# A change to a kernel

A Trainium2 kernel in raw Bass. Each change is traced through the code before it is run; then its result is given, and at the end why.

## The inputs

From the reference program:

~~~python
D_MODEL = 1024
BATCH = 1
SEQ = 1024
DEPTH = 1
N_META = 16
WINDOW = 128
BLOCK = 128
PREFIX = BLOCK
PAD_FRONT = PREFIX - N_META
ATT_HEADS = 8
ATT_KV_HEADS = 2
ATT_HEAD_DIM = 64
ATT_GROUP = ATT_HEADS // ATT_KV_HEADS
ATT_Q = ATT_HEADS * ATT_HEAD_DIM
ATT_KV = ATT_KV_HEADS * ATT_HEAD_DIM
DN_HEADS = 4
DN_HEAD_DIM = 128
DN_W = DN_HEADS * DN_HEAD_DIM
DN_CHUNK = 64
CONV_WIDTH = 4
D_FF = -(-8 * D_MODEL // (3 * 256)) * 256
RMS_EPS = 1e-6
IN_SIZES = (ATT_Q, ATT_KV, ATT_KV, DN_W, DN_W, DN_W, DN_W, DN_HEADS, DN_HEADS, D_MODEL, D_MODEL)
IN_WIDTH = ATT_Q + 2 * ATT_KV + 4 * DN_W + 2 * DN_HEADS + 2 * D_MODEL
kernel_name = "hybrid_swa_sink_gated_deltanet_parallel"
_drawn_inputs = setup_inputs
def setup_inputs(seed: int = 0) -> dict:
    key = jax.random.key(seed)
    ks = jax.random.split(key, 20)
    f32 = jnp.float32
    nrm = lambda k, shape, scale: jax.random.normal(k, shape, f32) * scale
    gain = lambda k, shape: 1.0 + 0.02 * jax.random.normal(k, shape, f32)
    dt = jnp.exp(jax.random.uniform(ks[5], (DEPTH, DN_HEADS), f32, jnp.log(1e-3), jnp.log(1e-1)))
    return {
        "x": nrm(ks[0], (BATCH, SEQ, D_MODEL), 1.0),
        "meta_tokens": nrm(ks[1], (N_META, D_MODEL), 1.0),
        "w_in": nrm(ks[2], (DEPTH, D_MODEL, IN_WIDTH), D_MODEL ** -0.5),
        "b_in": nrm(ks[3], (DEPTH, IN_WIDTH), 0.02),
        "conv_w": nrm(ks[4], (DEPTH, CONV_WIDTH, 3 * DN_W), CONV_WIDTH ** -0.5),
        "a_log": jnp.log(jax.random.uniform(ks[6], (DEPTH, DN_HEADS), f32, 1.0, 16.0)),
        "dt_bias": dt + jnp.log(-jnp.expm1(-dt)),
        "dn_norm_w": gain(ks[7], (DEPTH, DN_HEAD_DIM)),
        "att_sinks": nrm(ks[8], (DEPTH, ATT_HEADS), 1.0),
        "w_att_out": nrm(ks[9], (DEPTH, ATT_Q, D_MODEL), ATT_Q ** -0.5),
        "w_dn_out": nrm(ks[10], (DEPTH, DN_W, D_MODEL), DN_W ** -0.5),
        "w_out": nrm(ks[11], (DEPTH, D_MODEL, D_MODEL), D_MODEL ** -0.5),
        "norm_mix_pre": gain(ks[12], (DEPTH, D_MODEL)),
        "norm_mix_post": gain(ks[13], (DEPTH, D_MODEL)),
        "norm_ffn_pre": gain(ks[14], (DEPTH, D_MODEL)),
        "norm_ffn_post": gain(ks[15], (DEPTH, D_MODEL)),
        "w_ffn_in": nrm(ks[16], (DEPTH, D_MODEL, 2 * D_FF), D_MODEL ** -0.5),
        "w_ffn_out": nrm(ks[17], (DEPTH, D_FF, D_MODEL), D_FF ** -0.5),
    }
def setup_inputs(seed=0):
    import zlib
    import numpy as np
    out = dict(_drawn_inputs(seed))
    spreads = {}
    factors = {'dn_norm_w': 3.496,
     'att_sinks': 8.0,
     'norm_mix_post': 3.344,
     'norm_ffn_pre': 3.471,
     'norm_ffn_post': 4.973}
    for name, (base, spread) in spreads.items():
        noise = np.random.default_rng([zlib.crc32(name.encode()), seed]).standard_normal(out[name].shape)
        drawn = base * np.exp(spread * noise) if base else spread * noise
        out[name] = __import__('jax').numpy.asarray(drawn.astype(out[name].dtype))
    for name, factor in factors.items():
        out[name] = (out[name] * factor).astype(out[name].dtype)
    return out
~~~

## The kernel

This version passes the check below. Parts that the changes do not touch are left out, as marked.

~~~python
import concourse.bass as bass
from concourse import mybir
import numpy as np
F32 = mybir.dt.float32
F32R = mybir.dt.float32r
ACT = mybir.ActivationFunctionType
ALU = mybir.AluOpType
AX = mybir.AxisListType
P = 128
D = 1024
KT = D // P
TOK = 1024
NT = TOK // P
META = 16
LW = META + TOK
HALF = 512
FF = 2816
EPS = 1e-6
NEG = -1.0e30
DH = 4
HD = 64
GRP = 4
# ... lines 23 to 25 left out
R_BIAS, R_BG, R_PRE, R_POST, R_FPRE, R_FPOST, R_DNW, R_CONV = 0, 22, 38, 46, 54, 62, 70, 71
NROWS = R_CONV + 48
# ... lines 28 to 47 left out
def filled(op, c):
    lane = lane_of(op)
    if isinstance(c, int):
# ... lines 51 to 58 left out
def build(nc, x, meta, w_in, b_in, conv_w, a_log, dt_bias, dn_norm_w, att_sinks, w_att, w_dn, w_out,
# ... lines 60 to 72 left out
    def region(start, size):
        cur = [start]
        def take(name, shape, dt=F32):
            n = 4 * int(np.prod(shape[1:]))
            t = at(name, shape, dt, cur[0])
            cur[0] += (n + 31) // 32 * 32
            assert cur[0] <= start + size, (name, cur[0] - start, size)
            return t
        return take
# ... lines 82 to 84 left out
    ident = keep("ident", [P, P])
# ... lines 86 to 92 left out
    params = keep("params", [P, P])
# ... lines 94 to 100 left out
    half = keep("minus_half", [P, 1])
# ... lines 102 to 106 left out
    small = keep("small", [P, 96])
# ... lines 108 to 111 left out
    R2 = R1 + 65536
    R3 = R2 + 32768
    end = nc.sbuf_usable_end
    assert end - R3 >= 12288, (end, R3, end - R3)
    take = region(R0, R1 - R0)
    h_hi = take("h_hi", [P, KT, LW], F32R)
    h_lo = take("h_lo", [P, KT, LW], F32R)
    take = region(R1, R2 - R1)
    aq = take("att_q", [P, GRP, TOK])
    ak = take("att_k", [P, P + TOK])
    av = take("att_v", [P, P + TOK])
    vtok = take("att_v_tokens", [P, NT + 1, P])
    gz = take("dn_gate", [P, DH, TOK])
    kwin = take("k_window", [P, 2, META + 2 * P])
    qblk = take("q_block", [P, 2, GRP, P])
    vwin = [take("v_window0", [P, 2, P])]
    vmeta = take("v_meta", [META, P])
# ... lines 129 to 138 stand in the diff
    cs = take("stored", [P, 2, LW])
    take = region(R3, end - R3)
    sqc = take("qk_squares", [P, 2, LW])
    take = region(R0, R1 - R0)
    qkv = take("qkv", [P, 2, 12, P])
    names = ["X1", "X2", "X3", "X4", "X5", "X6", "X7", "X8", "En", "Ninv", "TT0", "t1", "DT", "DL", "attT0",
             "vb0", "kd0", "Z", "vn", "o1", "op", "osq", "on", "S"]
    buf = {k: take("b_" + k, [P, DH, P]) for k in names}
    vwin.append(take("v_window1", [P, 2, P]))
    where = dict(Dn="X1", B="X1", DnT="X2", BT="X2", D2="X3", D8="X3", B2="X3", D2T="X4", B2T="X4", D4="X5",
                 B4="X5", D4T="X6", M1="X7", M3="X7", W1="X7", W3="X7", M2="X8", M4="X8", W2="X8")
    for k, v in where.items():
        buf[k] = buf[v]
    take = region(R3, end - R3)
    buf.update({k: take("b_" + k, [P, DH, P]) for k in ("TT1", "attT1", "vb1", "kd1")})
    take = region(R2, R3 - R2)
    ya = take("y_att", [P, GRP, TOK])
    yd = take("y_dn", [P, DH, TOK])
    take = region(R0, R1 - R0)
    y_hi = take("y_hi", [P, KT, TOK], F32R)
    y_lo = take("y_lo", [P, KT, TOK], F32R)
    take = region(R1, R2 - R1)
    m_hi = take("m_hi", [P, KT, TOK], F32R)
    m_lo = take("m_lo", [P, KT, TOK], F32R)
    take = region(R2, R3 - R2)
    gin = take("gates_in", [P, 2, 2, TOK])
    mt = take("merge_parts", [P, 2, TOK])
    take = region(R2, R3 - R2)
    oT = take("o_T", [P, KT, TOK])
    take = region(R3, end - R3)
# ... lines 169 to 171 left out
    take = region(R0, R1 - R0)
    xtok = take("x_tokens", [P, NT, D])
    take = region(R0, R1 - R0)
    f_hi = take("f_hi", [P, KT, TOK], F32R)
    f_lo = take("f_lo", [P, KT, TOK], F32R)
    take = region(R1, R2 - R1)
    u_hi = take("u_hi", [P, KT, TOK], F32R)
    u_lo = take("u_lo", [P, KT, TOK], F32R)
    take = region(R2, R3 - R2)
    facc = take("ffn_sum", [P, KT, TOK])
    take = region(R3, end - R3)
    sg = take("silu_gate", [P, TOK])
    up = take("hidden", [P, TOK])
    take = region(R0, R1 - R0)
    x2b = take("x2_back", [P, KT, TOK])
    otile = take("out_tile", [P, 4, D])
    ps = nc.alloc_psum_tensor("ps", [P, 8, HALF], F32)
# ... lines 189 to 195 left out
    x_in = [sem("x_in0"), sem("x_in1")]
    x_sum, x_rs, x_nrm, x_tr, x_wt, x_hi, x_lo = (sem("x_sum"), sem("x_rs"), sem("x_nrm"), sem("x_tr"), sem("x_wt"),
                                                  sem("x_hi"), sem("x_lo"))
    par_in, par_tr, par_ok, wd_in, wd_h, wd_l = (sem("par_in"), sem("par_tr"), sem("par_ok"), sem("wd_in"),
# ... lines 200 to 228 left out
    TR = nc.tensor.transpose
    MM = nc.tensor.matmul
    def wait(eng, s, value):
        if isinstance(value, int) and value <= 0:
            return
        eng.wait_ge(s, value)
    def settle(eng):
        eng.wait_ge(consts, 1)
    def steps(eng, first, last, body, peel=0):
        for n in range(first, first + peel):
            body(n, n // 2, n % 2)
        s = first + peel
        if s == last:
            return
        assert (last - s) % 2 == 0
        if last - s == 2:
            for n in (s, s + 1):
                body(n, n // 2, n % 2)
            return
        with eng.Fori(0, (last - s) // 2) as i:
            for u in (0, 1):
                body(i * 2 + (s + u), i + (s + u) // 2, (s + u) % 2)
# ... lines 251 to 255 left out
    def delta_bank(op):
        return ps[:, 5 + lane_of(op), :].rearrange("p (h c) -> p h c", h=DH)
    def banks(b, n=2):
        return ps[:, b:b + n, :].rearrange("p a b -> p (a b)")
    def split_hi(n1, m1, u1):
        wait(nc.scalar, raw_in[u1], (m1 + 1) * 48)
        wait(nc.scalar, mm_done, n1 - 1)
        nc.scalar.activation(whi[:, u1], raw[:, u1], ACT.Copy).then_inc(w_hi, 1)
    def split_lo(n1, m1, u1):
        wait(nc.vector, w_hi, n1 + 1)
# ... lines 266 to 268 left out
    def dense(n, m, u, hi, lo, c0, nk=KT, meta_cols=False, ks=None, bank=0):
        if ks is None:
            wait(nc.tensor, w_lo, n + 1)
            wait(nc.tensor, evac[u], m)
            ks = list(range(nk))
        last = None
        groups = [(4 * u + bank + b, c0 + b * HALF, HALF) for b in range(2)]
        if meta_cols:
            groups.append((4 * u + 2, 0, META))
        for b, c, w in groups:
            for k in ks:
                for i, (a, mv) in enumerate(((whi, hi), (whi, lo), (wlo, hi))):
                    last = MM(ps[:, b, 0:w], a[:, u, k, :], mv[:, k, c:c + w],
                              start=(k == ks[0] and i == 0), stop=(k == ks[-1] and i == 2))
        return last
    block = nc.Block()
# ... lines 285 to 292 stand in the diff
        for dst, cnt, src in ((GRP, 18, b_in[K0:DAB0]), (R_BG, 16, b_in[G0:G0 + 2048]), (R_PRE, 8, n_pre),
                              (R_POST, 8, n_post), (R_FPRE, 8, f_pre), (R_FPOST, 8, f_post), (R_DNW, 1, dn_norm_w),
                              (R_CONV, 48, conv_w.rearrange("k c -> (k c)"))):
            sp.dma_start(prow[dst:dst + cnt, :], src.rearrange("(t p) -> t p", p=P)).then_inc(par_in, 16)
        def load(n, m, u, pieces):
            wait(sp, w_lo, n - 1)
            for dst, src in pieces:
                sp.dma_start(dst, src).then_inc(raw_in[u], 48 // len(pieces))
        def w_cols(w, c):
            return w[:, bass.ds(c, P)].rearrange("(k p) c -> p k c", p=P)
        def kv_w(n, m, u):
            load(n, m, u, [(raw[:, u], w_cols(w_in, (n - N_KV) * P + K0))])
        def q_w2(n, m, u):
            j = n - N_Q
            wait(sp, w_lo, n - 1)
            for g in range(2):
                sp.dma_start(raw[:, u, :, g * HD:(g + 1) * HD],
                             w_in[:, bass.ds(j * HD + g * GRP * HD, HD)].rearrange("(k p) c -> p k c", p=P)
                             ).then_inc(raw_in[u], 16 + 16 * g)
        def dn_w(n, m, u):
            load(n, m, u, [(raw[:, u], w_cols(w_in, (n - N_DN) * P + DN0))])
        def g_w(n, m, u):
            load(n, m, u, [(raw[:, u], w_cols(w_in, (n - N_G) * P + G0))])
        def merge_w(n, m, u):
            wait(sp, w_lo, n - 1)
            c = (n - N_MERGE) * P
            for g in range(2):
                src = w_att[g * GRP * HD:(g + 1) * GRP * HD, bass.ds(c, P)].rearrange("(j p) c -> p j c", p=HD)
                sp.dma_start(raw[g * HD:(g + 1) * HD, u, 0:4, :], src).then_inc(raw_in[u], 16)
            sp.dma_start(raw[:, u, 4:8, :], w_dn[:, bass.ds(c, P)].rearrange("(k p) c -> p k c", p=P)
# ... lines 323 to 337 stand in the diff
        dn_w(N_DN + 1, N_DN // 2, 1)
        def store_qkv(j, parity):
            sp.wait_ge(silu_ok, j + 1)
            sp.dma_start(qkv_d[bass.ds(j, 1)].rearrange("a p c -> p (a c)"), cs[:, parity, :]).then_inc(stored[parity], 16)
        def dn_step(n, m, u):
            dn_w(n, m, u)
            store_qkv(n - 2 - N_DN, u)
        steps(sp, N_DN + 2, N_DZ, dn_step)
        def dz_w(n, m, u):
            load(n, m, u, [(raw[:, u], w_cols(w_in, (n - N_DZ) * P + DZ0))])
            if n < N_DZ + 2:
# ... lines 349 to 353 left out
        def g_step(n, m, u):
            if not (isinstance(n, int) and n >= N_MERGE):
# ... lines 356 to 359 left out
            sp.dma_start(gate_d[bass.ds(n - 2 - N_G, 1)].rearrange("a p c -> p (a c)"), cs[:, u, 0:TOK]
# ... lines 361 to 368 left out
        def chunk_load(c, m, u):
            if isinstance(c, int) and c == 2:
                sp.wait_ge(full[lane_of("dS")], filled("dS", 0))
            elif not (isinstance(c, int) and c == 1):
                wait(sp, full[lane_of("P1")], filled("P1", c - 2))
            sp.dma_start(qkv[:, u], qkv_d[:, :, bass.ds((c - 1) * P + META, P)].rearrange("t p c -> p t c")
                         ).then_inc(qkv_in[u], 16)
        steps(sp, 1, NT + 1, chunk_load, peel=2)
        def gates_load(n, m, u):
            if isinstance(n, int) and n < N_MERGE + 2:
# ... lines 379 to 383 left out
            for g in range(2):
                sp.dma_start(gin[:, u, g, :], gate_d[bass.ds(j + 8 * g, 1)].rearrange("a p c -> p (a c)")
# ... lines 386 to 397 left out
        def ffn_weights(n0, s0, sz):
# ... lines 399 to 401 left out
            def out_w2(n, m, u):
                load(n, m, u, [(raw[:, u, 0:sz, :],
                                w_fo[s0 * P:(s0 + sz) * P, bass.ds((n - n0 - 2 * sz) * P, P)]
# ... lines 405 to 422 left out
        def out_store(t, m, u):
            sp.wait_ge(ot_ok, t + 1)
            sp.dma_start(out[bass.ds(t * P, P), :], otile[:, u, :]).then_inc(out_st[u], 16)
# ... lines 426 to 429 left out
    def _(pool):
        g = nc.gpsimd
        g.memset(ones[:], 1.0)
        g.memset(half[:], -0.5)
        g.memset(small[:, 4:5], 1.0 / D)
# ... lines 435 to 437 left out
        g.memset(ident[:], 0.0)
# ... lines 439 to 444 left out
        g.affine_select(out=ident[:], in_=ident[:], compare_op=ALU.not_equal, fill=1.0, base=0,
# ... lines 446 to 452 left out
        b3 = blocks16[:].rearrange("p (b c) -> p b c", c=16)
        g.affine_select(out=b3, in_=b3, compare_op=ALU.is_ge, fill=0.0, base=0,
                        pattern=[[-16, 8], [0, 16]], channel_multiplier=1)
        g.drain()
        g.affine_select(out=b3, in_=b3, compare_op=ALU.is_ge, fill=0.0, base=15,
                        pattern=[[16, 8], [0, 16]], channel_multiplier=-1)
        g.affine_select(out=band[:, META:META + P], in_=band[:, META:META + P], compare_op=ALU.is_gt, fill=NEG,
                        base=0, pattern=[[1, P]], channel_multiplier=-1)
        g.affine_select(out=band[:, META + P:], in_=band[:, META + P:], compare_op=ALU.is_ge, fill=NEG,
                        base=0, pattern=[[-1, P]], channel_multiplier=1)
        g.drain()
# ... lines 464 to 487 stand in the diff
        def qk_square(j, m, u):
            pool.wait_ge(silu_ok, j + 1)
            if not (isinstance(j, int) and j < 2):
                pool.wait_ge(qk_sum, j - 1)
            g.tensor_tensor(sqc[:, u, :], cs[:, u, :], cs[:, u, :], ALU.mult).then_inc(qk_sq, 1)
        steps(pool, 0, 2 * DH, qk_square, peel=2)
        pool.wait_ge(dz_ok, DH)
        g.tensor_scalar(gz[:], gz[:], params[:, R_DNW:R_DNW + 1], None, ALU.mult).then_inc(gz_ok, 1)
        pool.wait_ge(norm_ok, 1)
        g.tensor_tensor(rr[:], rr[:], half[:].unsqueeze(2).to_broadcast([P, NT + 1, 8]), ALU.pow)
        g.drain()
        pool.wait_ge(cols_ok, 3)
        g.tensor_tensor(cols[:, :, 16:20], cols[:, :, 40:44], rr[:, :, 4:8], ALU.mult)
        g.tensor_scalar(cols[:, :, 32:36], rr[:, :, 0:4], float(P) ** -0.5, None, ALU.mult)
        g.drain()
        g.tensor_tensor(cols[:, :, 12:16], cols[:, :, 16:20], rr[:, :, 4:8], ALU.mult)
        g.tensor_tensor(cols[:, :, 36:40], cols[:, :, 32:36], cols[:, :, 32:36], ALU.mult)
        g.drain()
        g.tensor_scalar(cols[:, :, 12:16], cols[:, :, 12:16], -1.0, None, ALU.mult)
        g.drain()
        g.tensor_tensor(cols[:, :, 28:32], cols[:, :, 12:16], cols[:, :, 20:24], ALU.mult)
        g.drain()
        OF, OE = small[:, 44:48], small[:, 48:52]
        S2, S2S = ([scols[:, s, o:o + 4] for s in range(2)] for o in (12, 16))
        def front_cols(c, u):
            g.tensor_copy(fcols[:, u, :], cols[:, bass.ds(c, 1), 0:20].rearrange("p a c -> p (a c)")
                          ).then_inc(col_ok, 1)
        def scan_cols(c, u):
            g.tensor_copy(scols[:, u, :], cols[:, bass.ds(c, 1), 20:40].rearrange("p a c -> p (a c)"))
# ... lines 517 to 520 left out
        def plus_one(dst, src, c, signal, L=P):
            pool.wait_ge(free[lane_of(src)], filled(src, c))
            g.tensor_tensor(buf[dst][0:L, :, 0:L], buf[src][0:L, :, 0:L],
                            ident[0:L, 0:L].unsqueeze(1).to_broadcast([L, DH, L]), ALU.add).then_inc(signal, 1)
        def out_norm(c, u):
            pool.wait_ge(ored_ok, c)
            g.tensor_tensor(OE, OE, S2S[u], ALU.mult)
            g.drain()
            g.tensor_scalar(OE, OE, 1.0 / P, EPS, ALU.mult, ALU.add)
            g.drain()
            g.tensor_tensor(OE, OE, half[:].to_broadcast([P, 4]), ALU.pow)
            g.drain()
            g.tensor_tensor(OF, OE, S2[u], ALU.mult)
            g.drain()
            g.tensor_tensor(buf["on"][:], buf["op"][:], OF.unsqueeze(2).to_broadcast([P, DH, P]),
                            ALU.mult).then_inc(on_ok, 1)
        def windows(c, u, first=False):
            if not first:
                pool.wait_ge(s_full, att_filled("O1", c - 2))
            g.tensor_copy(kwin[:, u, META:], ak[:, bass.ds((c - 1) * P, 2 * P)])
            g.tensor_copy(vwin[u][:], vtok[:, bass.ds(c - 1, 2), :])
            g.tensor_copy(qblk[:, u], aq[:, :, bass.ds((c - 1) * P, P)]).then_inc(win_ok, 1)
        def probs(c, i):
            pool.wait_ge(rec_ok, (c - 1) * 4 + (i + 1))
            pb = prob[:, i % 2]
            g.tensor_tensor(pb, pb, small[:, 56 + 2 * (i % 2):58 + 2 * (i % 2)].unsqueeze(2)
                            .to_broadcast([P, 2, META + 2 * P]), ALU.mult).then_inc(pr_ok, 1)
# ... lines 548 to 576 left out
        def merge_add(n, m, u):
            pool.wait_ge(evac[u], m + 1)
            wait(pool, m_l, n - N_MERGE)
            g.tensor_tensor(mt[:, 0, :], mt[:, 0, :], mt[:, 1, :], ALU.add).then_inc(mrg, 1)
        steps(pool, N_MERGE, N_OUT, merge_add, peel=2)
        def sum_squares(base, count):
            for k in range(count):
# ... lines 584 to 586 left out
                else:
                    g.drain()
                    g.tensor_tensor(acc[:], acc[:], sqt[:], ALU.add).then_inc(o_acc, 1)
        def rms_pow(r):
            pool.wait_ge(n_add, r)
            g.tensor_tensor(small[:, 0:8], small[:, 8:16], half[:].to_broadcast([P, 8]), ALU.pow).then_inc(n_pow, 1)
# ... lines 593 to 601 left out
        for sz in FF_GROUPS:
            def hidden_lo(j, m, u, done=done, n0=n0):
                pool.wait_ge(u_h, j + (done + 1))
                g.tensor_tensor(u_lo[:, bass.ds(j, 1), :].rearrange("p a c -> p (a c)"), up[:],
                                u_hi[:, bass.ds(j, 1), :].rearrange("p a c -> p (a c)").bitcast(F32),
                                ALU.subtract).then_inc(u_l, 1)
            steps(pool, 0, sz, hidden_lo)
            done += sz
            n0 += 2 * sz + KT
        sum_squares(2 * KT, KT)
        rms_pow(3)
# ... lines 613 to 629 stand in the diff
        def bias(base, j):
            return params[:, bass.ds(j + base, 1)]
        def kv_out(n, m, u):
            split_hi(*after(n, m, u))
            act.wait_ge(mm_done, n + 1)
            dst = (ak, av)[n]
            a.activation(dst[:, P:], banks(4 * u), ACT.Identity, bias=params[:, GRP + n:GRP + n + 1])
            a.activation(dst[:, P - META:P], ps[:, 4 * u + 2, 0:META], ACT.Identity,
                         bias=params[:, GRP + n:GRP + n + 1]).then_inc(evac[u], 1)
        kv_out(0, 0, 0)
        kv_out(1, 0, 1)
        def q_out(n, m, u):
            split_hi(*after(n, m, u))
            act.wait_ge(mm_done, n + 1)
            settle(act)
            a.activation(aq[:, bass.ds(n - N_Q, 1), :].rearrange("p a c -> p (a c)"), banks(4 * u), ACT.Identity,
                         bias=bias(0, n - N_Q)).then_inc(evac[u], 1)
        steps(act, N_Q, N_DN, q_out)
        def silu_conv(j, parity):
            act.wait_ge(conv_ok, j + 1)
            if not isinstance(j, int):
# ... lines 651 to 653 left out
            if not isinstance(j, int) or 2 <= j < 10:
# ... lines 655 to 659 left out
        def dn_out(n, m, u):
            split_hi(*after(n, m, u))
            j = n - N_DN
            if not (isinstance(n, int) and n == N_DN):
# ... lines 664 to 667 left out
            settle(act)
            a.activation(rawc[:, u, 3 + META:], banks(4 * u), ACT.Identity, bias=b)
            a.activation(rawc[:, u, 3:3 + META], ps[:, 4 * u + 2, 0:META], ACT.Identity, bias=b).then_inc(evac[u], 1)
        act.wait_ge(consts, 3)
        act.wait_ge(x_lo, NT + 1)
        steps(act, N_DN, N_DN + 8, dn_out, peel=4)
        steps(act, N_DN + 8, N_DZ, dn_out, peel=4)
        def dz_out(n, m, u):
# ... lines 676 to 680 left out
            a.activation(gz[:, n - N_DZ, :], banks(4 * u), ACT.Silu, bias=bias(R_BIAS, n - N_DZ + 18)).then_inc(dz_ok, 1)
# ... lines 682 to 684 left out
        def gate_out(n, m, u):
# ... lines 686 to 688 left out
            settle(act)
            a.activation(cs[:, u, 0:TOK], banks(4 * u), ACT.Sigmoid, bias=bias(R_BG, n - N_G)).then_inc(silu_ok, 1)
# ... lines 691 to 719 left out
        def exps(c, i):
            act.wait_ge(nm_ok, (c - 1) * 4 + (i + 1))
            s = i % 2
            for h in range(2):
                a.activation(prob[:, s, h, :], prob[:, s, h, :], ACT.Exp, scale=HD ** -0.5,
                             bias=tiny[:, 56 + 4 * s + h:57 + 4 * s + h], accum_out=tiny[:, 64 + 4 * s + h:65 + 4 * s + h])
            a.activation(tiny[:, 66 + 4 * s:68 + 4 * s], tiny[:, 58 + 4 * s:60 + 4 * s], ACT.Exp).then_inc(ex_ok, 1)
        def probs_T(c, kv):
            act.wait_ge(p_full, (c - 1) * 2 + (kv + 2))
            a.activation(pt[0:META, 0, :], ps[0:META, APB, :], ACT.Copy)
            a.activation(pt[:, 1:3, :], ps[:, APB + 1:APB + 3, :], ACT.Copy).then_inc(p_free, 1)
        def att_out(c, kv):
            act.wait_ge(s_full, att_filled(f"O{kv}", c))
            settle(act)
            a.activation(ya[kv * HD:(kv + 1) * HD, :, bass.ds((c - 1) * P, P)],
                         ps[kv * HD:(kv + 1) * HD, AS, :].rearrange("p (j c) -> p j c", j=GRP),
# ... lines 736 to 742 left out
        def out_squares(c):
            act.wait_ge(free[lane_of("P2")], filled("P2", c))
            for h in range(DH):
                last = a.activation(buf["osq"][:, h, :], buf["op"][:, h, :], ACT.Square,
                                    accum_out=small[:, 48 + h:49 + h])
# ... lines 748 to 782 left out
        def merge_hi(n, m, u):
            split_hi(*after(n, m, u))
            act.wait_ge(mrg, n - N_MERGE + 1)
            settle(act)
            a.activation(m_hi[:, bass.ds(n - N_MERGE, 1), :].rearrange("p a c -> p (a c)"), mt[:, 0, :],
                         ACT.Copy).then_inc(m_h, 1)
        steps(act, N_MERGE, N_OUT, merge_hi, peel=0)
        def square(src, idx):
            settle(act)
            wait(act, o_acc, idx)
            a.activation(sqt[:], src, ACT.Square).then_inc(o_sq, 1)
        def out_evac(n, m, u):
            split_hi(*after(n, m, u))
            act.wait_ge(mm_done, n + 1)
            if isinstance(n, int) and n == N_OUT:
                act.wait_ge(m_l, KT)
            settle(act)
            dst = oT[:, bass.ds(n - N_OUT, 1), :].rearrange("p a c -> p (a c)")
            a.activation(dst, banks(4 * u), ACT.Copy).then_inc(evac[u], 1)
            a.drain()
            square(dst, n - N_OUT)
        steps(act, N_OUT, N_FF, out_evac, peel=2)
# ... lines 805 to 811 left out
        for gi, sz in enumerate(FF_GROUPS):
            def gate(n, m, u, n0=n0, done=done):
                split_hi(*after(n, m, u))
                if u == 0:
                    act.wait_ge(mm_done, n + 1)
                    act.wait_ge(f_l, KT)
                    wait(act, up_ok, m - n0 // 2 + done)
                    a.activation(sg[:], banks(0), ACT.Silu).then_inc(sg_ok, 1)
                    a.drain().then_inc(evac[0], 1)
                else:
                    j = m - n0 // 2
                    act.wait_ge(up_ok, j + (done + 1))
                    settle(act)
                    a.activation(u_hi[:, bass.ds(j, 1), :].rearrange("p a c -> p (a c)"), up[:],
                                 ACT.Copy).then_inc(u_h, 1)
            steps(act, n0, n0 + 2 * sz, gate, peel=2)
# ... lines 828 to 836 left out
            n0 = n1 + KT
        for k in range(KT):
            act.wait_ge(fa_ok, k + 1)
            square(facc[:, k, :], 2 * KT + k)
        def out_copy(t, m, u):
            act.wait_ge(ot_ps, t + 1)
            if not (isinstance(t, int) and t < 2):
                act.wait_ge(out_st[u], m * 16)
            a.activation(otile[:, u, :], banks(2 * u), ACT.Copy).then_inc(ot_ok, 1)
        steps(act, 0, NT, out_copy, peel=2)
    @block.vector
# ... lines 848 to 868 stand in the diff
        split_lo(1, 0, 1)
        steps(dve, 2, N_DN, lambda n, m, u: split_lo(n, m, u))
        split_lo(N_DN, N_DN // 2, 0)
        def conv(n, m, u):
            split_lo(*after(n, m, u))
            j = n - N_DN
            dve.wait_ge(evac[u], m + 1)
            if not (isinstance(n, int) and n < N_DN + 2):
                dve.wait_ge(silu_ok, j - 1)
            v.tensor_scalar(cv[:, u, :], rawc[:, u, 0:LW], params[:, bass.ds(j + R_CONV, 1)], None, ALU.mult)
            for k in range(1, 4):
                v.drain()
                last = v.scalar_tensor_tensor(cv[:, u, :], rawc[:, u, k:k + LW],
                                              params[:, bass.ds(j + (R_CONV + 12 * k), 1)], cv[:, u, :],
                                              ALU.mult, ALU.add)
            last.then_inc(conv_ok, 1)
        steps(dve, N_DN, N_DZ, conv, peel=2)
        dve.wait_ge(dab_mm, 1)
        dve.wait_ge(bc_in, 64)
        v.tensor_tensor(dab_b[:, 0:4], dab_b[:, 0:4], dtb[:], ALU.add)
        v.drain()
        v.tensor_tensor(dabx[:], ps[:, 3, 0:8 * (NT + 1)].rearrange("p (t c) -> p t c", c=8),
                        dab_b[:].unsqueeze(1).to_broadcast([P, NT + 1, 8]), ALU.add).then_inc(dab_add, 1)
        dve.wait_ge(qk_sum, 2 * DH)
        v.tensor_scalar(rr[:].rearrange("p t c -> p (t c)"), ps[:, 7, 0:8 * (NT + 1)], EPS, None,
                        ALU.add).then_inc(norm_ok, 1)
# ... lines 895 to 898 left out
        v.tensor_scalar(dabe[:, :, 4:8], dabe[:, :, 4:8], 1.0, None, ALU.add)
        v.drain()
        v.tensor_tensor(dabx[:, :, 0:4], dabx[:, :, 0:4], dabe[:, :, 0:4], ALU.add)
        v.reciprocal(cols[:, :, 40:44], dabe[:, :, 4:8])
        v.tensor_scalar(tiny[:, 52:56], tiny[:, 48:52], -1.0, None, ALU.mult)
        v.drain()
        v.tensor_tensor(cols[:, :, 0:4], dabx[:, :, 0:4], tiny[:, 52:56].unsqueeze(1).to_broadcast([P, NT + 1, 4]),
                        ALU.mult).then_inc(dab_g, 1)
# ... lines 907 to 909 left out
        c36 = [ps[:, 3, 128 * i:128 * i + 36].rearrange("p (t c) -> p t c", c=4) for i in range(2)]
# ... lines 911 to 916 left out
        v.tensor_copy(vtok[:, 1:, :], banks(AS).rearrange("p (t c) -> p t c", c=P)).then_inc(s_free, 1)
        dve.wait_ge(p_full, 1)
        v.tensor_copy(vmeta[:], ps[0:META, APB, 0:P]).then_inc(p_free, 1)
# ... lines 920 to 924 left out
        def exponents(c, u, L=P):
# ... lines 926 to 928 left out
            v.scalar_tensor_tensor(buf["DL"][0:L, :, 0:L], buf["t1"][0:L, :, 0:L], -1.0,
                                   mask_low[0:L, 0:L].unsqueeze(1).to_broadcast([L, DH, L]),
                                   ALU.mult, ALU.add).then_inc(a2_ok, 1)
            v.tensor_tensor(buf["DT"][0:L, :, 0:L], buf["t1"][0:L, :, 0:L],
                            mask_up[0:L, 0:L].unsqueeze(1).to_broadcast([L, DH, L]), ALU.add).then_inc(a1_ok, 1)
            v.drain()
        def minus_a(c, u, L=P):
# ... lines 936 to 938 left out
            for h in range(DH):
                last = v.scalar_tensor_tensor(buf["t1"][0:L, h, 0:L], delta_bank("KK")[0:L, h, 0:L],
                                              fcols[0:L, u, 12 + h:13 + h], buf["DL"][0:L, h, 0:L],
                                              ALU.mult, ALU.mult)
            last.then_inc(free[lane], 1)
        def diagonal(c, L=P):
            v.tensor_tensor(buf["Dn"][0:L, :, 0:L], buf["t1"][0:L, :, 0:L],
                            blocks16[0:L, 0:L].unsqueeze(1).to_broadcast([L, DH, L]), ALU.mult).then_inc(dn_ok, 1)
        def att_T(c, u):
            dve.wait_ge(dt_ok, c + 1)
            evac_of("KQ", c, lambda b: v.tensor_tensor(buf[f"attT{u}"][:], b, buf["DT"][:], ALU.mult))
        def values(c, u, L=P):
            evac_of("vT", c, lambda b: v.tensor_tensor(
                buf[f"vb{u}"][0:L], b[0:L], fcols[0:L, u, 16:20].unsqueeze(2).to_broadcast([L, DH, P]), ALU.mult))
        def keys(c, u, L=P):
            evac_of("kT", c, lambda b: v.tensor_tensor(
                buf[f"kd{u}"][0:L], b[0:L], fcols[0:L, u, 8:12].unsqueeze(2).to_broadcast([L, DH, P]), ALU.mult))
        def copy_of(op, c, L=P):
            evac_of(op, c, lambda b: v.tensor_copy(buf[op][0:L, :, 0:L], b[0:L, :, 0:L]))
        def add_of(op, prev, c, L=P):
            evac_of(op, c, lambda b: v.tensor_tensor(buf[op][0:L, :, 0:L], b[0:L, :, 0:L], buf[prev][0:L, :, 0:L],
                                                     ALU.add))
# ... lines 961 to 982 left out
        def z_rows(c, u):
# ... lines 984 to 986 left out
            for h in range(DH):
                last = v.scalar_tensor_tensor(buf["Z"][:, h, :], delta_bank("KS")[:, h, :], scols[:, u, 8 + h:9 + h],
                                              buf[f"vb{u}"][:, h, :], ALU.mult, ALU.add)
            last.then_inc(free[lane], 1)
        def state_out(c, u):
            evac_of("P1", c, lambda b: v.tensor_tensor(
                buf["o1"][:], b, scols[:, u, 0:4].unsqueeze(2).to_broadcast([P, DH, P]), ALU.mult))
        def state(c, u):
            lane = lane_of("dS")
            dve.wait_ge(full[lane], filled("dS", c))
            for h in range(DH):
                last = v.scalar_tensor_tensor(buf["S"][:, h, :], buf["S"][:, h, :], scols[:, u, 4 + h:5 + h],
                                              delta_bank("dS")[:, h, :], ALU.mult, ALU.add)
            last.then_inc(free[lane], 1)
            v.drain()
        def out_sum(c):
            evac_of("P2", c, lambda b: v.tensor_tensor(buf["op"][:], b, buf["o1"][:], ALU.add))
        def gated(c):
            evac_of("oT", c, lambda b: v.tensor_tensor(yd[:, :, bass.ds((c - 1) * P, P)], b,
                                                       gz[:, :, bass.ds((c - 1) * P, P)], ALU.mult))
        def scores(c, i):
# ... lines 1008 to 1011 left out
            mask = band_now if isinstance(c, int) and c == 1 else band
            v.tensor_tensor(pb, ps[:, AS:AS + 2, 0:META + 2 * P],
                            mask[:].unsqueeze(1).to_broadcast([P, 2, META + 2 * P]), ALU.add).then_inc(s_free, 1)
# ... lines 1015 to 1019 left out
            v.scalar_tensor_tensor(t0, t0, HD ** -0.5, sink[:, kh:kh + 2], ALU.mult, ALU.max)
            v.drain()
            v.tensor_scalar(tiny[:, 56 + 4 * s:58 + 4 * s], t0, -1.0, None, ALU.mult)
            v.tensor_tensor(tiny[:, 58 + 4 * s:60 + 4 * s], sink[:, kh:kh + 2], t0, ALU.subtract).then_inc(nm_ok, 1)
        def denominators(c, i):
            s = i % 2
            dve.wait_ge(ex_ok, (c - 1) * 4 + (i + 1))
            v.tensor_tensor(tiny[:, 76 + 2 * s:78 + 2 * s], tiny[:, 64 + 4 * s:66 + 4 * s],
                            tiny[:, 66 + 4 * s:68 + 4 * s], ALU.add)
            v.drain()
            v.reciprocal(small[:, 56 + 2 * s:58 + 2 * s], tiny[:, 76 + 2 * s:78 + 2 * s]).then_inc(rec_ok, 1)
# ... lines 1031 to 1077 left out
        for i, src in enumerate((ya, yd)):
            dve.wait_ge(y_h, i + 1)
            v.tensor_tensor(y_lo[:, 4 * i:4 * i + 4, :], src[:], y_hi[:, 4 * i:4 * i + 4, :].bitcast(F32),
                            ALU.subtract).then_inc(y_l, 1)
        def merge_mul(n, m, u):
# ... lines 1083 to 1086 left out
            v.tensor_tensor(mt[:, 0, :], banks(4 * u), gin[:, u, 0, :], ALU.mult)
            v.tensor_tensor(mt[:, 1, :], banks(4 * u + 2), gin[:, u, 1, :], ALU.mult).then_inc(evac[u], 1)
            dve.wait_ge(m_h, n - N_MERGE + 1)
            v.tensor_tensor(m_lo[:, bass.ds(n - N_MERGE, 1), :].rearrange("p a c -> p (a c)"), mt[:, 0, :],
                            m_hi[:, bass.ds(n - N_MERGE, 1), :].rearrange("p a c -> p (a c)").bitcast(F32),
# ... lines 1092 to 1094 left out
        def rms(r):
            dve.wait_ge(n_mm, r)
            v.tensor_scalar(small[:, 8:16], ps[:, 7, 0:8], 1.0 / D, EPS, ALU.mult, ALU.add).then_inc(n_add, 1)
            dve.wait_ge(n_pow, r)
            v.tensor_tensor(sqt[:].rearrange("p (t c) -> p t c", c=P), ident[:].unsqueeze(1).to_broadcast([P, NT, P]),
                            small[:, 0:8].unsqueeze(2).to_broadcast([P, NT, P]), ALU.mult).then_inc(n_dg, 1)
            dve.wait_ge(n_bc, r)
            v.tensor_copy(rb[:], banks(5)).then_inc(n_rb, 1)
            v.drain()
        rms(1)
        for k in range(KT):
            v.scalar_tensor_tensor(oT[:, k, :], oT[:, k, :], params[:, R_POST + k:R_POST + k + 1], rb[:],
                                   ALU.mult, ALU.mult)
            dve.wait_ge(xt_ps, k + 1)
            v.drain()
            v.tensor_tensor(oT[:, k, :], oT[:, k, :], banks(2 * (k % 2)), ALU.add).then_inc(x2_ok, 1)
        rms(2)
        for k in range(KT):
            if k >= 2:
                dve.wait_ge(f_l, k - 1)
            v.scalar_tensor_tensor([sg, up][k % 2][:], oT[:, k, :], params[:, R_FPRE + k:R_FPRE + k + 1], rb[:],
                                   ALU.mult, ALU.mult).then_inc(fw, 1)
        n0, done = N_FF, 0
        for gi, sz in enumerate(FF_GROUPS):
            def prod(n, m, u, n0=n0, done=done):
                split_lo(*after(n, m, u))
                if u == 1:
# ... lines 1122 to 1124 left out
                    wait(dve, u_l, j + done)
                    v.tensor_tensor(up[:], banks(4), sg[:], ALU.mult).then_inc(up_ok, 1)
                    v.drain().then_inc(evac[1], 1)
            steps(dve, n0, n0 + 2 * sz, prod, peel=2)
            n1 = n0 + 2 * sz
            def down(n, m, u, n1=n1, gi=gi, split=True):
# ... lines 1131 to 1133 left out
                dst = facc[:, bass.ds(n - n1, 1), :].rearrange("p a c -> p (a c)")
                if gi == 0:
                    if isinstance(n, int) and n == n1:
                        dve.wait_ge(x2_st, 16)
                    last = v.tensor_copy(dst, banks(4 * u))
                else:
                    last = v.tensor_tensor(dst, dst, banks(4 * u), ALU.add)
# ... lines 1141 to 1143 left out
            if gi == 0:
                steps(dve, n1, n1 + KT, down, peel=2)
# ... lines 1146 to 1152 left out
                down(n1 + KT - 1, (n1 + KT - 1) // 2, 1, split=False)
            done += sz
            n0 = n1 + KT
        rms(3)
        dve.wait_ge(x2_back, 16)
        for k in range(KT):
            v.scalar_tensor_tensor(facc[:, k, :], facc[:, k, :], params[:, R_FPOST + k:R_FPOST + k + 1], rb[:],
                                   ALU.mult, ALU.mult)
            v.drain()
            v.tensor_tensor(facc[:, k, :], facc[:, k, :], x2b[:, k, :], ALU.add).then_inc(x3_ok, 1)
    @block.tensor
# ... lines 1164 to 1180 stand in the diff
        steps(pe, N_Q, N_DN, lambda n, m, u: dense(n, m, u, h_hi, h_lo, META).then_inc(mm_done, 1))
        def conv_in_mm(n, m, u):
            dense(n, m, u, h_hi, h_lo, META, meta_cols=True).then_inc(mm_done, 1)
        def with_sums(n, m, u):
            conv_in_mm(n, m, u)
            j = n - N_DN - 2
            pe.wait_ge(qk_sq, j + 1)
            for t in range(NT + 1):
                c = max(0, META + (t - 1) * P)
                last = MM(ps[:, 7, bass.ds(j + 8 * t, 1)], sqc[:, u, c:c + P], ones[:, 0:1], start=True, stop=True)
            last.then_inc(qk_sum, 1)
# ... lines 1192 to 1195 left out
        for t in range(NT + 1):
            c = max(0, META + (t - 1) * P)
            for k in range(KT):
                for i, (h, w) in enumerate(((h_hi, wd_hi), (h_hi, wd_lo), (h_lo, wd_hi))):
                    last = MM(ps[:, 3, 8 * t:8 * t + 8], h[:, k, c:c + P], w[:, k, :],
                              start=(k == 0 and i == 0), stop=(k == KT - 1 and i == 2))
        last.then_inc(dab_mm, 1)
        plain = lambda n, m, u: dense(n, m, u, h_hi, h_lo, META).then_inc(mm_done, 1)
# ... lines 1204 to 1208 left out
        MM(ps[:, 3, 0:36].rearrange('p (t c) -> p t c', c=4), upper[:], g_all, start=True, stop=True)
        MM(ps[:, 3, 128 + 4:128 + 36].rearrange('p (t c) -> p t c', c=4), ones[:], cols[:, 1:, 0:4], start=True, stop=True)
        MM(ps[:, 3, 128:128 + 4], ones[0:META, :], cols[0:META, 0, 0:4], start=True, stop=True).then_inc(cum_mm, 1)
# ... lines 1212 to 1214 left out
        for t in range(NT):
            last = TR(banks(AS)[:, t * P:(t + 1) * P], av[:, P + t * P:2 * P + t * P], ident[:])
        last.then_inc(s_full, 1)
        TR(ps[0:META, APB, 0:P], av[:, P - META:P], ident[:]).then_inc(p_full, 1)
        def fill(op, c, L, make, *waits):
            lane = lane_of(op)
            pe.wait_ge(free[lane], filled(op, c) - 1) if not (isinstance(c, int) and filled(op, c) == 1) else None
# ... lines 1222 to 1229 left out
        def own(op, c, u, L=P, *waits):
# ... lines 1231 to 1233 left out
            eye = ident[0:L, 0:L]
# ... lines 1235 to 1238 left out
            make = {"gam": lambda h: MM(bank(h), fcols[0:L, u, h:h + 1].to_broadcast([L, L]), upper[0:L, 0:L],
# ... lines 1240 to 1242 left out
                    "vT": lambda h: TR(delta_bank("vT")[0:L, h, :], q(8 + h), ident[:]),
                    "kT": lambda h: TR(delta_bank("kT")[0:L, h, :], q(4 + h), ident[:]),
                    "DnT": lambda h: TR(bank(h), X("Dn", h), eye),
                    "Ninv": lambda h: TR(bank(h), X("M4", h), eye)}
# ... lines 1247 to 1251 left out
        def scan_of(op, c, u, *waits):
# ... lines 1253 to 1257 left out
            if op == "oT":
                fill(op, c, P, lambda h: TR(delta_bank(op)[:, h, :], X("on", h), ident[:]), *waits)
            else:
                fill(op, c, P, lambda h: MM(delta_bank(op)[:, h, :], *pair[op](h), start=True, stop=True), *waits)
        def score(c, i, u):
# ... lines 1263 to 1268 left out
            for j in range(2):
                last = MM(ps[:, AS + j, 0:META + 2 * P], qblk[r, u, j0 + j, :], kwin[r, u, :], start=True, stop=True)
            last.then_inc(s_full, 1)
        def prob_T(c, i):
# ... lines 1273 to 1276 left out
            for j in range(2):
                o = slice((j0 + j) * P, (j0 + j + 1) * P)
                TR(ps[0:META, APB, o], prob[:, i % 2, j, 0:META], ident[:])
                for b in range(2):
                    last = TR(ps[:, APB + 1 + b, o], prob[:, i % 2, j, META + b * P:META + (b + 1) * P], ident[:])
            if i % 2:
                last.then_inc(p_full, 1)
        def att_out(c, kv, u):
# ... lines 1285 to 1288 left out
            MM(ps[r, AS, :], vmeta[:, r], pt[0:META, 0, :], start=True, stop=False)
            MM(ps[r, AS, :], vwin[u][:, 0, r], pt[:, 1, :], start=False, stop=False)
            MM(ps[r, AS, :], vwin[u][:, 1, r], pt[:, 2, :], start=False, stop=True).then_inc(s_full, 1)
# ... lines 1292 to 1372 left out
        def merge(n, m, u):
            wait(pe, w_lo, n + 1)
            wait(pe, evac[u], m)
# ... lines 1376 to 1380 left out
        def rms(r, slot_tiles):
# ... lines 1382 to 1384 left out
            for t in range(NT):
                last = MM(ps[:, 7, t:t + 1], acc[:, t * P:(t + 1) * P], ones[:, 0:1], start=True, stop=True)
            last.then_inc(n_mm, 1)
            pe.wait_ge(n_dg, r)
            for b in range(2):
                last = MM(ps[:, 5 + b, :], ones[:], sqt[:, b * HALF:(b + 1) * HALF], start=True, stop=True)
# ... lines 1391 to 1393 left out
        for k in range(KT):
            if k >= 2:
                pe.wait_ge(x2_ok, k - 1)
            for t in range(NT):
                last = TR(banks(2 * (k % 2))[:, t * P:(t + 1) * P], xtok[:, t, k * P:(k + 1) * P], ident[:])
# ... lines 1399 to 1414 left out
        def out_T(t, m, u):
            if not (isinstance(t, int) and t < 2):
                pe.wait_ge(ot_ok, t - 1)
            for k in range(KT):
                last = TR(banks(2 * u)[:, k * P:(k + 1) * P], facc[:, k, t * P:(t + 1) * P], ident[:])
# ... lines 1420 to 1425 left out
def kernel(**inputs):
# ... lines 1427 to 1438 left out
    result = nc.dram_tensor("out_0", (1, TOK, D), _mybir.dt.float32, kind="ExternalOutput").ap()
# ... lines 1440 to 1442 left out
~~~

## The check

Each version is built for the chip and then run in the instruction-level simulator with its race detector on. The run must end, and the outputs must be finite and agree with the reference within bounds. A version can fail by a data race, a semaphore race, a deadlock, NaN or inf, wrong values, a read of memory that it has not written, or a refusal by the build. The simulator fills memory that was never written with NaN and refuses most reads of bytes that still belong to an earlier tile.

## Change 1, to the kernel above

~~~diff
--- before.py
+++ after.py
@@ -129,10 +129,14 @@
     prob = take("prob", [P, 2, 2, META + 2 * P])
     pt = take("prob_T", [P, 3, GRP * P])
     take = region(R2, R3 - R2)
-    xin = take("x_in", [P, 2, D])
+    xmeta = take("x_meta", [META, D])
     xn = take("x_norm", [P, 2, D])
-    xw = take("x_weighted", [P, 1, D])
+    xw = take("x_weighted", [P, 2, D])
     prow = take("param_rows", [P, P])
+    take = region(R3, end - R3)
+    xsq = take("x_square", [P, 2, D])
+    take = region(R2 - 4 * NT * D, 4 * NT * D)
+    xin = take("x_in", [P, NT, D])
     take = region(R2, R3 - R2)
     rawc = take("conv_in", [P, 2, 3 + LW])
     cv = take("conv_sum", [P, 2, LW])
@@ -285,8 +289,8 @@
     block.__enter__()
     @block.sync
     def _(sp):
-        sp.dma_start(xin[0:META, 0, :], meta).then_inc(x_in[0], 16)
-        sp.dma_start(xin[:, 1, :], x[0:P, :]).then_inc(x_in[1], 16)
+        sp.dma_start(xmeta[:], meta).then_inc(x_in[0], 16)
+        sp.dma_start(xin[:, 0, :], x[0:P, :]).then_inc(x_in[1], 16)
         bq = b_in[Q0:Q0 + 512].rearrange("(g j c) -> g j c", g=2, c=HD)
         sp.dma_start(prow[0:GRP, 0:HD], bq[0]).then_inc(par_in, 16)
         sp.dma_start(prow[0:GRP, HD:P], bq[1]).then_inc(par_in, 16)
@@ -323,15 +327,16 @@
                          ).then_inc(raw_in[u], 16)
         def out_w(n, m, u):
             load(n, m, u, [(raw[:, u], w_cols(w_out, (n - N_OUT) * P))])
+        def x_load(t, m, u):
+            sp.wait_ge(x_in[u], m * 16)
+            sp.dma_start(xin[:, bass.ds(t - 1, 1), :].rearrange("p a c -> p (a c)"),
+                         x[bass.ds((t - 1) * P, P), :]).then_inc(x_in[u], 16)
+        steps(sp, 2, NT + 1, x_load, peel=1)
         kv_w(0, 0, 0)
         kv_w(1, 0, 1)
         for dst, src in ((dab_b, b_in[DAB0:DAB0 + 8]), (dtb, dt_bias), (alog, a_log), (sink, att_sinks)):
             sp.dma_start(dst[:], src.rearrange("(a c) -> a c", a=1).to_broadcast([P, src.shape[0]])).then_inc(bc_in, 16)
         sp.dma_start(wd_raw[:], w_in[:, DAB0:DAB0 + 8].rearrange("(k p) c -> p k c", p=P)).then_inc(wd_in, 16)
-        def x_load(t, m, u):
-            wait(sp, x_nrm, t - 1)
-            sp.dma_start(xin[:, u, :], x[bass.ds((t - 1) * P, P), :]).then_inc(x_in[u], 16)
-        steps(sp, 2, NT + 1, x_load, peel=1)
         for n in range(N_Q, N_DN):
             q_w2(n, n // 2, n % 2)
         dn_w(N_DN, N_DN // 2, 0)
@@ -464,24 +469,31 @@
         g.tensor_copy(band_now[:], band[:])
         g.drain()
         g.memset(band_now[:, META:META + P], NEG).then_inc(consts, 1)
-        def x_rsqrt(t, w):
+        def x_rsqrt(t, u, w=P):
             settle(pool)
             pool.wait_ge(x_sum, t + 1)
-            g.tensor_tensor(small[0:w, 2:3], small[0:w, 0:1], small[0:w, 4:5], ALU.mult)
+            if not (isinstance(t, int) and t < 2):
+                pool.wait_ge(x_nrm, t - 1)
+            g.tensor_tensor(small[0:w, 2:3], small[0:w, u:u + 1], small[0:w, 4:5], ALU.mult)
             g.drain()
             g.tensor_scalar(small[0:w, 2:3], small[0:w, 2:3], EPS, None, ALU.add)
             g.drain()
-            g.tensor_tensor(small[0:w, 3:4], small[0:w, 2:3], half[0:w, :], ALU.pow).then_inc(x_rs, 1)
-        def x_low(t, w, c):
+            g.tensor_tensor(small[0:w, 6 + u:7 + u], small[0:w, 2:3], half[0:w, :], ALU.pow).then_inc(x_rs, 1)
+        def x_low(t, u, c, w=P):
             pool.wait_ge(x_hi, t + 1)
-            g.tensor_tensor(h_lo[:, :, bass.ds(c, w)], xw[:, 0, 0:KT * w].rearrange("p (k c) -> p k c", k=KT),
+            g.tensor_tensor(h_lo[:, :, bass.ds(c, w)], xw[:, u, 0:KT * w].rearrange("p (k c) -> p k c", k=KT),
                             h_hi[:, :, bass.ds(c, w)].bitcast(F32), ALU.subtract).then_inc(x_lo, 1)
-        x_rsqrt(0, META)
-        x_low(0, META, 0)
         def x_step(t, m, u):
-            x_rsqrt(t, P)
-            x_low(t, P, (t - 1) * P + META)
-        steps(pool, 1, NT + 1, x_step)
+            x_rsqrt(t, u)
+            if isinstance(t, int):
+                x_low(0, 0, 0, META)
+            else:
+                x_low(t - 2, u, (t - 3) * P + META)
+        x_rsqrt(0, 0, META)
+        x_rsqrt(1, 1)
+        steps(pool, 2, NT + 1, x_step, peel=1)
+        for t in (NT - 1, NT):
+            x_low(t, t % 2, (t - 1) * P + META)
         pool.wait_ge(x_lo, NT + 1)
         pool.wait_ge(par_tr, 1)
         g.memset(rawc[:, :, 0:3], 0.0).then_inc(consts, 1)
@@ -613,17 +625,32 @@
     @block.scalar
     def _(act):
         a = nc.scalar
-        def x_tile(t, m, u, w=P, c=0):
+        def x_square(t, m, u):
             act.wait_ge(x_in[u], (m + 1) * 16)
-            wait(act, x_nrm, t)
-            a.activation(xw[0:w, 0, :], xin[0:w, u, :], ACT.Square, accum_out=small[0:w, 0:1]).then_inc(x_sum, 1)
+            if not (isinstance(t, int) and t < 2):
+                act.wait_ge(x_rs, t - 1)
+            if isinstance(t, int) and t == 0:
+                src, w = xmeta[:], META
+            else:
+                src, w = xin[:, bass.ds(t - 1, 1), :].rearrange("p a c -> p (a c)"), P
+            settle(act)
+            a.activation(xsq[0:w, u, :], src, ACT.Square, accum_out=small[0:w, u:u + 1]).then_inc(x_sum, 1)
+        def x_high(t, u, c, w=P):
             act.wait_ge(x_wt, t + 1)
             settle(act)
-            a.activation(h_hi[:, :, bass.ds(c, w)], xw[:, 0, 0:KT * w].rearrange("p (k c) -> p k c", k=KT),
+            a.activation(h_hi[:, :, bass.ds(c, w)], xw[:, u, 0:KT * w].rearrange("p (k c) -> p k c", k=KT),
                          ACT.Copy).then_inc(x_hi, 1)
-            act.wait_ge(x_lo, t + 1)
-        x_tile(0, 0, 0, META, 0)
-        steps(act, 1, NT + 1, lambda t, m, u: x_tile(t, m, u, P, (t - 1) * P + META))
+        def x_step(t, m, u):
+            x_square(t, m, u)
+            if isinstance(t, int):
+                x_high(0, 0, 0, META)
+            else:
+                x_high(t - 2, u, (t - 3) * P + META)
+        x_square(0, 0, 0)
+        x_square(1, 0, 1)
+        steps(act, 2, NT + 1, x_step, peel=1)
+        for t in (NT - 1, NT):
+            x_high(t, t % 2, (t - 1) * P + META)
         split_hi(0, 0, 0)
         act.wait_ge(wd_in, 16)
         a.activation(wd_hi[:], wd_raw[:], ACT.Copy).then_inc(wd_h, 1)
@@ -848,21 +875,38 @@
     def _(dve):
         v = nc.vector
         dve.wait_ge(par_tr, 1)
-        v.tensor_copy(params[:, 0:NROWS], ps[:, 7, 0:NROWS]).then_inc(par_ok, 1)
+        v.tensor_copy(params[:, 0:NROWS], ps[:, 3, 0:NROWS]).then_inc(par_ok, 1)
         v.drain()
-        def x_tile(t, m, u, w=P):
+        def x_norm(t, u):
             dve.wait_ge(x_rs, t + 1)
-            wait(dve, x_tr, t - 1)
-            v.tensor_scalar(xn[0:w, u, :], xin[0:w, u, :], small[0:w, 3:4], None, ALU.mult).then_inc(x_nrm, 1)
+            if isinstance(t, int) and t == 0:
+                src, w = xmeta[:], META
+            else:
+                src, w = xin[:, bass.ds(t - 1, 1), :].rearrange("p a c -> p (a c)"), P
+            v.tensor_scalar(xn[0:w, u, :], src, small[0:w, 6 + u:7 + u], None, ALU.mult).then_inc(x_nrm, 1)
+        def x_weight(t, u, w=P):
             dve.wait_ge(x_tr, t + 1)
-            v.tensor_tensor(xw[:, 0, 0:KT * w].rearrange("p (k c) -> p k c", k=KT),
-                            banks(4 + 0)[:, 0:KT * w].rearrange("p (k c) -> p k c", k=KT),
+            if not (isinstance(t, int) and t < 2):
+                dve.wait_ge(x_lo, t - 1)
+            v.tensor_tensor(xw[:, u, 0:KT * w].rearrange("p (k c) -> p k c", k=KT),
+                            banks(4 + 2 * u)[:, 0:KT * w].rearrange("p (k c) -> p k c", k=KT),
                             params[:, R_PRE:R_PRE + KT].unsqueeze(2).to_broadcast([P, KT, w]),
                             ALU.mult).then_inc(x_wt, 1)
-        x_tile(0, 0, 0, META)
-        x_tile(1, 0, 1)
-        steps(dve, 2, NT, lambda t, m, u: x_tile(t, m, u))
-        x_tile(NT, NT // 2, 0)
+        x_norm(0, 0)
+        x_norm(1, 1)
+        x_weight(0, 0, META)
+        x_norm(2, 0)
+        x_weight(1, 1)
+        x_norm(3, 1)
+        def x_step(t, m, u):
+            x_weight(t - 2, u)
+            v.drain()
+            x_norm(t, u)
+        steps(dve, 4, NT, x_step)
+        x_weight(NT - 2, 0)
+        x_norm(NT, 0)
+        x_weight(NT - 1, 1)
+        x_weight(NT, 0)
         split_lo(0, 0, 0)
         dve.wait_ge(wd_h, 1)
         v.tensor_tensor(wd_lo[:], wd_raw[:], wd_hi[:].bitcast(F32), ALU.subtract).then_inc(wd_l, 1)
@@ -1164,17 +1208,16 @@
     def _(pe):
         pe.wait_ge(consts, 1)
         pe.wait_ge(par_in, 160)
-        TR(ps[:, 7, 0:NROWS], prow[0:NROWS, :], ident[0:NROWS, 0:NROWS]).then_inc(par_tr, 1)
+        TR(ps[:, 3, 0:NROWS], prow[0:NROWS, :], ident[0:NROWS, 0:NROWS]).then_inc(par_tr, 1)
         def x_tile(t, m, u, w=P):
             pe.wait_ge(x_nrm, t + 1)
-            wait(pe, x_wt, t)
-            if isinstance(t, int) and t == 0:
-                pe.wait_ge(par_ok, 1)
+            if not (isinstance(t, int) and t < 2):
+                pe.wait_ge(x_wt, t - 1)
             for k in range(KT):
-                last = TR(banks(4)[:, k * w:(k + 1) * w], xn[0:w, u, k * P:(k + 1) * P], ident[0:w, 0:w])
+                last = TR(banks(4 + 2 * u)[:, k * w:(k + 1) * w], xn[0:w, u, k * P:(k + 1) * P], ident[0:w, 0:w])
             last.then_inc(x_tr, 1)
         x_tile(0, 0, 0, META)
-        steps(pe, 1, NT + 1, x_tile)
+        steps(pe, 1, NT + 1, x_tile, peel=2)
         pe.wait_ge(x_lo, NT + 1)
         for n in range(2):
             dense(n, 0, n, h_hi, h_lo, META, meta_cols=True).then_inc(mm_done, 1)
~~~

### Trace

1. Hunks in diff order.
   - Layout: `xmeta` is new, `xin` becomes `[P, NT, D]` at `R2 - 4 * NT * D`, `xw` gets two slots, and `xsq` sits at R3.
   - SP: the meta rows go to `xmeta`, the first tile goes to `xin[:, 0]`, and `x_load` moves ahead of `kv_w` and waits on `x_in[u]`.
   - Pool: `x_rsqrt` uses `small` columns u, 2 and 6+u; `x_low` runs two tiles late.
   - ACT: `x_square` writes `xsq[u]` and `small[u]`; `x_high` runs two tiles late.
   - DVE: params come from bank 3; `x_norm` and `x_weight` are split.
   - PE: the params transpose goes to bank 3; tiles go to `banks(4 + 2 * u)`, and the `par_ok` wait is gone.

2. Space. In R2, xmeta 4096 + xn 8192 + xw 8192 + prow 512 = 20992, under 32768. xsq is 8192 of R3, and `assert end - R3 >= 12288` covers it. xin is 8 * 1024 * 4 = 32768, exactly its region.

3. What lies under xin? It covers R1+32768 to R1+65536. From R1: aq ends at 16384, ak at 20992, av at 25600, vtok at 30208, gz at 46592, kwin at 48768, qblk at 52864, vwin0 at 53888, vmeta at 54400, prob at 58752, pt at 64896. So xin overlaps gz through pt. The earliest matrix outputs, ak, av and aq, lie below it. gz is first written in `dz_out`, after projections that PE starts only after `pe.wait_ge(x_lo, NT + 1)`. The window buffers' printed writers come later still. Pool set-up lines are partly left out; none of the printed ones touches this range.

4. R2 and R3 reuse. `g.memset(rawc[:, :, 0:3], 0.0)` hits xmeta and xn bytes. It follows `pool.wait_ge(x_lo, NT + 1)`; the ninth x_lo needs x_hi 9, hence x_wt 9 and x_tr 9, so every xn and xmeta read is over. sqc over xsq waits on `silu_ok`, later on the same chain.

5. Loads. x_in[0] receives meta, then t=2, 4, 6, 8; x_in[1] receives t=1, 3, 5, 7. At t=2, m=1, the wait is 16; at t=3, m=1, it is 16 on x_in[1]; at t=8, m=4, it is 64. Each semaphore therefore has one DMA in flight, which is what the Trainium skill's DMA page asks for when it warns that two transfers sharing a semaphore can satisfy a wait early. `x_square` waits for (m+1)*16: t=2 needs 32, t=8 needs 80. Every slot is written once, so no load overwrites a live tile. The peel of one leaves 3..8, an even count, with parity u=1 then 0.

6. ACT. `x_square(0)` and `x_square(1)` run freely; t=2 waits x_rs 1, t=5 waits x_rs 4, t=8 waits x_rs 7. Does that protect `small[u]`? Tile t-2's rsqrt reads it in its first operation, and x_rs rises on its last, so yes. The same chain orders the rewrite of xsq[u].
   x_high: t=2 (peeled) does the meta tile; t=3 does tile 1 at column (3-3)*128+16 = 16; t=8 does tile 6 at 656; the tail does 7 at 784 and 8 at 912, ending at 1040 = LW. Tile parity t-2 equals u. Nine x_hi in all.

7. Pool. `x_rsqrt(t)` rewrites `small[6+u]` after x_nrm >= t-1, so `x_norm(t-2)` has read it. The order is rs0, rs1, rs2, low0, rs3, low1, ..., rs8, low6, low7, low8: nine x_lo with the same columns as x_high.
   Is the temporary `small[:, 2:3]` safe? rs1's multiply follows rs0's pow without a drain; formerly the x_sum chain through x_nrm separated them. The pow reads column 2 and the next multiply overwrites it: write after read on one engine. The earlier writes of column 2 are closed by `g.drain()` before the pow. The Trainium skill's GPSIMD page says consecutive Pool instructions are no barrier between cores, but that each core starts the next instruction only once it finishes its share; here each partition belongs to one core in both instructions. That orders the read before the overwrite, though the detector's view of it is a small residual risk.

8. DVE. Order: nrm0, nrm1, wt0, nrm2, wt1, nrm3; loop t=4..7 does wt(t-2), drain, nrm(t); then wt6, nrm8, wt7, wt8. Counts are nine and nine. xn[0] is rewritten at nrm2 after wt0 waited x_tr 1; at t=4, wt2 waited x_tr 3; nrm8 follows wt6, which waited x_tr 7. All cover the transposes of the tile being replaced.
   xw[u]: wt2 waits x_lo 1, wt5 waits 4, wt8 waits 7. `x_low(t-2)` itself waited on x_hi, so both readers are done. Params are copied with a `v.drain()` before use.

9. PE and PSUM. Tile t writes banks 4-5 or 6-7, waiting x_wt >= t-1 from t=2 on: t=2 waits 1, t=8 waits 7, so the DVE read of that bank pair is over. The other parity uses other banks, so the collision rule on the PSUM page is not met. With the params in bank 3, is the lost `par_ok` wait needed? PE's first later bank 3 write is the dab matmul, after x_lo 9; DVE's copy precedes its own x_weight in the chain with a drain, so it is ordered. `dense` n=1 writes banks 4, 5, 6 after x_lo 9, hence after x_wt 9. The peel of two covers t=1, 2, then 3..8 in pairs.

10. Deadlock? For nrm(t), rs(t) follows low(t-3), which needs high(t-3) and wt(t-3), earlier in DVE order. ACT's sq(t) follows high(t-3) and needs x_rs t-1, that is rs(t-2). wt(t-2) needs x_tr t-1, which needs nrm(t-2) and wt(t-4), and x_lo t-3, that is low(t-4), which needs wt(t-4). Check t=4: nrm4 needs rs4, after low1, after high1, after wt1, already issued. At t=8: nrm8 needs rs8 after low5, after wt5, which ran in the loop at t=7. Each dependency points back, so there is no cycle. SP's loads wait only on DMAs.

11. Legality and values. Pool touches only SBUF; DVE has one PSUM input in `x_weight`; the transposes write 128-column pieces inside a bank. The meta tile uses w=16 in xmeta, xn, the identity slice and xw, so no unwritten row is read. `small[0:w, 6 + u:7 + u]` is written by rs(t) before nrm(t); columns 6 and 7 do not touch the 1/D constant in column 4.

12. Weighing. No certain fault is found. The riskiest new access is xin under gz through pt, closed by `pe.wait_ge(x_lo, NT + 1)`; the second is the Pool rewrite of `small[:, 2:3]` after pow, resting on per-core order. The forecast is that the version passes, with a data race as the likeliest alternative.

Verdict before the run: it passes the check (chance of passing: 83 in 100).

### Result

The version failed with a data race.

~~~text
RaceCondition: Single-core race (core 0)
WRITE(small_74) without proper synchronization with prior op READ(small_74) which is Pool instruction #30, but this WRITE is only synchronized with Pool instructions through #29.
Prior Instruction I-779 :  PL TensorTensor out=[dt.float32@small_74_set+6:[[96, 16], [1, 1]]] in=[dt.float32@small_74_set+2:[[96, 16], [1, 1]], dt.float32@minus_half_68_set:[[1, 16], [1, 1]]] op=AluOpType.pow  update:S[x_rs]++1
Current Instruction I-782 :  PL TensorTensor wait:S[x_sum]>=2 out=[dt.float32@small_74_set+2:[[96, 128], [1, 1]]] in=[dt.float32@small_74_set+1:[[96, 128], [1, 1]], dt.float32@small_74_set+4:[[96, 128], [1, 1]]] op=AluOpType.mult 
~~~

## Trying a fix

The write is the first multiply of `x_rsqrt(1, 1)`, I-782: it waits `x_sum` >= 2 and writes `small` column 2 on 128 partitions. The prior read is I-779, Pool #30, the pow of `x_rsqrt(0, 0, META)`, which reads that column on 16 partitions. The last `g.drain()` before the pow covers only through #29. Step 7 saw the pair and took it for ordered. Change 1 set it off by placing the two calls back to back. Later pairs are open too: `x_low` stands between them, but for rs(t+1) the `x_sum` chain and the `x_nrm` wait reach only rs(t-1). While every call shares column 2, a repair must finish each pow before the next multiply. One drain at the head of `x_rsqrt` serves every call; a second column per parity would need its own ordering argument.

~~~diff
--- before.py
+++ after.py
@@ -471,4 +471,5 @@
         g.memset(band_now[:, META:META + P], NEG).then_inc(consts, 1)
         def x_rsqrt(t, u, w=P):
+            g.drain()
             settle(pool)
             pool.wait_ge(x_sum, t + 1)
~~~

The new drain follows the previous call's pow, so I-779 is complete before any later write of `small` column 2, in the straight calls and in the loop. It moves no semaphore count and no byte, and waits only on Pool work already issued, so it adds no cycle. The xn, xw, xsq, `small[u]` and bank rewrites recount as ordered. The remaining risk is a second fault hidden so far, such as a left-out writer under `xin`. Chance of passing: 85 in 100.

The patched version passed the check.

The run confirms that the head drain ends the race and that the check finds no second fault; the patched version was not run on a chip. The drain completes each pow before the next call's multiply, in every call. By the per-core order described below, a chip already keeps that order, so what the patch mends is the order that the check asks for. It gives up any overlap of a pending `x_low` with the next `x_rsqrt`. One phrase of the cause is too wide: "`x_low` stands between them" fails for tiles 1 and 2, since `x_step(2)` calls `x_rsqrt` before `x_low(0, 0, 0, META)`.

## Why change 1 failed

The deciding rule comes from the message: the race detector does not count Pool queue order alone as ordering a read before a later overwrite. Before the change, `wait(act, x_nrm, t)` held each new `x_sum` until the previous tile's pow was done.

Only the checker objects here. Both operands start at partition 0, so each shared partition has one core, which the GPSIMD page says finishes its share first.

The trace in hindsight. Step 7 went wrong. It asked about the right pair, "rs1's multiply follows rs0's pow without a drain", and saw that the old `x_sum` chain through `x_nrm` was gone. It then closed the question with the GPSIMD page's per-core order. That reasoning speaks to the chip; the step named the race detector's view of it but set it aside, without support, as "a small residual risk". Step 12 kept it only as a second risk, so the forecast passed a race that was certain.

The printed code showed the gap. `x_square(1)` skips the `x_rs` wait because of `if not (isinstance(t, int) and t < 2)`, so nothing that `x_rsqrt(1, 1)` waits for comes after the first pow.

Steps 6 and 8 hold: their waits order the rewrites of `small[u]`, `xsq[u]`, `xn` and `xw`.

To carry over. When a pipelining change lets two Pool instructions reuse one scratch column, find, between the last read and the next write, a drain or a semaphore wait that cannot pass before that read is done; per-core order on the chip does not satisfy the race detector.
